# A change to a kernel

A Trainium2 kernel in Tile. Each change is traced through the code before it is run; then its result is given, and at the end why.

## The inputs

From the reference program:

~~~python
D_MODEL = 1024
BATCH = 1
SEQ = 256
DEPTH = 1
D_MIX = D_MODEL
MLSTM_HEADS = 4
MLSTM_DQK = D_MODEL // 16
MLSTM_DV = D_MODEL // 8
GDN_HEADS = 4
GDN_DK = D_MODEL // 8
GDN_DV = D_MODEL // 8
CONV_K = 4
CHUNK = 64
GATE_SOFTCAP = 15.0
ML_QK = MLSTM_HEADS * MLSTM_DQK
ML_V = MLSTM_HEADS * MLSTM_DV
GD_QK = GDN_HEADS * GDN_DK
GD_V = GDN_HEADS * GDN_DV
SPLIT_SIZES = (ML_QK, ML_QK, ML_V, ML_V, MLSTM_HEADS, MLSTM_HEADS,
               GD_QK, GD_QK, GD_V, GD_V, GDN_HEADS, GDN_HEADS)
SPLIT_OFFSETS = tuple(int(o) for o in np.cumsum(SPLIT_SIZES)[:-1])
D_IN_PROJ = int(sum(SPLIT_SIZES))
N_MEM = 256
XA_HEADS = 4
XA_DH = D_MODEL // XA_HEADS
N_EXPERTS = 32
TOP_K = 4
D_EXPERT = D_MODEL
SWIGLU_LIMIT = 7.0
SWIGLU_ALPHA = 1.702
MOE_BLOCK = 256
DEEPNORM_ALPHA = (2.0 * DEPTH) ** 0.25
DEEPNORM_BETA = (8.0 * DEPTH) ** -0.25
LN_EPS = 1e-5
NORM_EPS = 1e-6
kernel_name = 'hybrid_mlstm_gdn_memxattn_moe_deepnorm'
~~~

The reference program's inputs, by name, type and shape:

~~~text
x: float32 [1, 256, 1024]
mem: float32 [1, 256, 1024]
w_in: float32 [1, 1024, 3600]
mlstm_b_i: float32 [1, 4]
mlstm_b_f: float32 [1, 4]
mlstm_norm_w: float32 [1, 512]
gdn_conv_w: float32 [1, 4, 1536]
gdn_a_log: float32 [1, 4]
gdn_dt_bias: float32 [1, 4]
gdn_norm_w: float32 [1, 128]
w_out: float32 [1, 1024, 1024]
ln1_g: float32 [1, 1024]
ln1_b: float32 [1, 1024]
xa_wq: float32 [1, 1024, 1024]
xa_wk: float32 [1, 1024, 1024]
xa_wv: float32 [1, 1024, 1024]
xa_wo: float32 [1, 1024, 1024]
ln2_g: float32 [1, 1024]
ln2_b: float32 [1, 1024]
router_w: float32 [1, 1024, 32]
router_b: float32 [1, 32]
exp_w_gu: float32 [1, 32, 1024, 2048]
exp_b_gu: float32 [1, 32, 2048]
exp_w_down: float32 [1, 32, 1024, 1024]
exp_b_down: float32 [1, 32, 1024]
ln3_g: float32 [1, 1024]
ln3_b: float32 [1, 1024]
~~~

## The kernel

This version passes the check below. Parts that the changes do not touch are left out, as marked.

~~~python
import math
from contextlib import ExitStack
import concourse.bass as bass
import concourse.tile as tile
from concourse import mybir
from concourse.masks import make_identity
from concourse._compat import with_exitstack
F32 = mybir.dt.float32
F32R = mybir.dt.float32r
BF16 = mybir.dt.bfloat16
I32 = mybir.dt.int32
U32 = mybir.dt.uint32
AF = mybir.ActivationFunctionType
ALU = mybir.AluOpType
AX = mybir.AxisListType
P = 128
D = 1024
KT = 8
T = 256
NH = 4
NE = 32
SLOTS = 64
ALPHA = 2.0 ** 0.25
LN_EPS = 1e-5
NORM_EPS = 1e-6
BIG = 1.0e30
OFF = 10000.0
RSQRT_MAGIC = 1597463007.0
C_MLQ, C_MLK, C_MLV, C_MLO = 0, 256, 512, 1024
C_IF, C_GQ, C_GK, C_GV, C_GZ, C_BA = 1536, 1544, 2056, 2568, 3080, 3592
ORDER = "gk0 mv0 gk1 mk0 mq0 gq0 gv0 mo0 mv1 gv1 gz0 gq1 mo1 gz1"
N_WARM3 = 5
RINGS = (6, 3, 6, 5)
WARM = 10
EARLY = 3
SLOTS2 = ("mth", "mtl", "kTh", "kTl", "vmh", "vml")
class Lanes:
    def __init__(self):
        self.now, self.lanes = 0.0, []
    def add(self, gen, delay=0.0):
        self.lanes.append([self.now + delay, gen])
    def run(self, main):
        blocked = None
        while True:
            lane = next((l for l in self.lanes if l[0] <= self.now), None)
            if lane is not None:
                self.step(lane)
            elif blocked is None or blocked():
                blocked = None
                try:
                    got = next(main)
                except StopIteration:
                    return
                if callable(got):
                    blocked = got
                else:
                    self.now += got
            else:
                self.now = min(l[0] for l in self.lanes)
    def step(self, lane):
        try:
            busy, later = next(lane[1])
            self.now += busy
            lane[0] = self.now + later
        except StopIteration:
            self.lanes.remove(lane)
    def drain(self):
        while self.lanes:
            lane = min(self.lanes, key=lambda l: l[0])
            self.now = max(self.now, lane[0])
            self.step(lane)
class Engines:
    def __init__(self, tc):
        self.tc, self.nc, self.ordered = tc, tc.nc, set()
    def __getattr__(self, n):
        e = getattr(self.nc, n)
        return InOrder(self.tc, e) if n in self.ordered else e
class InOrder:
    def __init__(self, tc, eng):
        self.tc, self.eng = tc, eng
    def __getattr__(self, n):
        f = getattr(self.eng, n)
        return lambda *a, **k: self.tc.keep_in_program_order(f(*a, **k))
@with_exitstack
def kernel_body(
    ctx: ExitStack,
    tc: tile.TileContext,
    x, x_t, mem_t, w_in, small, mlstm_norm_w, gdn_norm_w, w_out, ln1_g, ln1_b, xa_wq, xa_wk, xa_wv, xa_wo, ln2_g, ln2_b, ln2_c,
    router_w, router_b, exp_w_gu, exp_b_gu, exp_w_down, exp_b_down, ln3_g, ln3_b,
    out,
    dbg=None,
    n_experts=NE,
    slots=SLOTS,
):
    nc = Engines(tc)
    nc.ordered = {"gpsimd"}
    dbg = dbg or {}
    cst = ctx.enter_context(tc.tile_pool(name="cst", bufs=1, side="left"))
    psp = ctx.enter_context(tc.tile_pool(name="psp", bufs=1, space=bass.MemoryType.PSUM))
    def psum(name):
        return psp.tile([P, 512], F32, tag="tr", name=name, bufs=2)
    def tap(name, ap, sl):
        if name in dbg:
            nc.sync.dma_start(dbg[name][sl], ap)
    ident = cst.tile([P, P], F32, tag="ident", name="ident")
    make_identity(nc, ident)
    rings = [ctx.enter_context(tc.tile_pool(name="ring0", bufs=RINGS[0], side="left"))]
    taken2 = []
    def chunk(name, r=0):
        if r == 2:
            taken2.append(name)
            return at([P, 2048], SLOTS2[(len(taken2) - 1) % 6], name=name)
        return rings[r].tile([P, 2048], F32, tag=f"w{r}", name=name)
    com = ctx.enter_context(tc.tile_pool(name="com", bufs=1, side="left"))
    cw_s = ExitStack()
    cw = cw_s.enter_context(tc.tile_pool(name="cw", bufs=1, side="left"))
    mix_s = ExitStack()
    mix = mix_s.enter_context(tc.tile_pool(name="mix", bufs=1, side="right"))
    def ct(shape, tag, dtype=F32, name=None, bufs=None):
        return com.tile(shape, dtype, tag=tag, name=name or tag, bufs=bufs)
    def wt(shape, tag, dtype=F32, name=None, bufs=None):
        return cw.tile(shape, dtype, tag=tag, name=name or tag, bufs=bufs)
    def ft(shape, tag, dtype=F32, name=None, bufs=None):
        return mix.tile(shape, dtype, tag=tag, name=name or tag, bufs=bufs)
# ... lines 125 to 128 left out
    xs = (ct([P, KT, T], "xth", F32R), ct([P, KT, T], "xtl", F32R))
    xt_in = chunk("xt_in").rearrange("p (k t) -> p k t", k=KT)
    for q in range(4):
        nc.sync.dma_start(xt_in[:, 2 * q:2 * q + 2, :], x_t[q * 256:q * 256 + 256, :].rearrange("(k p) t -> p k t", p=P))
    sml = ft([P, 178], "sml")
    junk0 = ft([P, 1], "junk0")
# ... lines 135 to 146 left out
    class Block:
        def __init__(self, src, c0, name, then=None, rows=None):
            self.src, self.c0, self.name, self.then, self.rows = src, c0, name, then, rows
        def load(self):
            if self.rows is not None:
                self.tv = chunk(self.name).rearrange("p (k c) -> p k c", k=4)
                nc.sync.dma_start(self.tv, self.src[0, self.rows * 512:self.rows * 512 + 512, self.c0:self.c0 + 512]
                                  .rearrange("(k p) c -> p k c", p=P))
                self.parts = [None, None]
                return
            self.tv = chunk(self.name).rearrange("p (k c) -> p k c", k=KT)
            for ks in [slice(k, k + 2) for k in (0, 2, 4, 6)] if self.name == "gk0" else (slice(0, KT),):
                nc.sync.dma_start(self.tv[:, ks, :],
                                  self.src[0, ks.start * P:ks.stop * P, self.c0:self.c0 + 256].rearrange("(k p) c -> p k c", p=P))
            if self.then is not None:
                self.then()
            self.parts = [None, None]
        def split(self, hf):
# ... lines 165 to 167 left out
            hi, lo = both[:, 0], both[:, 1]
            eng = nc.gpsimd if self.name in pool_split and hf == 1 else nc.vector
            for ks in (slice(0, 2), slice(2, 4)) if self.name == "gk0" else (slice(0, 4),):
                src = self.tv[:, hf * 4:hf * 4 + 4][:, ks] if self.rows is None else self.tv[:, :, hf * 256:hf * 256 + 256]
                i = nc.scalar.activation(hi[:, ks], src, AF.Copy)
                j = eng.tensor_sub(lo[:, ks], src, hi[:, ks])
                if self.name == "gk0":
                    pin(i)
# ... lines 176 to 179 left out
    def products(pieces):
# ... lines 181 to 185 left out
        def ahead(i):
            n = blocks.index(pieces[min(i, len(pieces) - 1)]["blk"])
            while loaded[0] < len(blocks) and loaded[0] <= n + RINGS[0] - 2:
                blocks[loaded[0]].load()
                loaded[0] += 1
            while cut[0] < len(pieces) and cut[0] <= i + (2 if i else 1):
                pieces[cut[0]]["blk"].split(pieces[cut[0]]["part"])
                cut[0] += 1
        for n, p in enumerate(pieces):
            blk, hf, fresh = p["blk"], p["hf"], False
            if p["ready"] is not None and not p["ready"]():
                ahead(n - 1)
# ... lines 198 to 204 left out
            for j in p["js"]:
                o = ps[:, j * T:j * T + T]
                js = slice(j * P, j * P + P)
                for k4 in range(4):
                    k = hf * 4 + k4
                    kx = k if blk.rows is None else k4
                    if p["feat"]:
                        a = (wh[:, k4, js], wl[:, k4, js], xh[:, kx, :], xl[:, kx, :])
                    else:
                        a = (xh[:, kx, js], xl[:, kx, js], wh[:, k4, :], wl[:, k4, :])
                    nc.tensor.matmul(o, a[0], a[2], start=fresh, stop=False, skip_group_check=True)
                    fresh = False
                    nc.tensor.matmul(o, a[0], a[3], start=False, stop=False, skip_group_check=True)
                    nc.tensor.matmul(o, a[1], a[2], start=False, stop=(k == KT - 1), skip_group_check=True)
                    if p["fine"]:
                        yield 0.32
# ... lines 221 to 224 left out
    def pp(name):
        return psp.tile([P, 512], F32, tag="pp", name=name, bufs=2)
    def sv(name):
        return psp.tile([P, 512], F32, tag="sv", name=name, bufs=4)
    def transpose_split(src, c, xs, bank=psum, qs=(0, 1), later=0.0):
        for q in qs:
            ps = bank("ps_tr")
            pv = ps.rearrange("p (k t) -> p k t", k=4)
            for i in range(4):
                k = q * 4 + i
                nc.tensor.transpose(pv[:, i, :], src[:, k * P:k * P + P], ident)
            nc.scalar.activation(xs[0][:, q * 4:q * 4 + 4, c * P:c * P + P], pv, AF.Copy)
            nc.vector.tensor_sub(xs[1][:, q * 4:q * 4 + 4, c * P:c * P + P], pv,
                                 xs[0][:, q * 4:q * 4 + 4, c * P:c * P + P])
            yield 0.86, later
    def xs_pair(tag="xt"):
        return (ct([P, KT, T], tag + "h", F32R), ct([P, KT, T], tag + "l", F32R))
    def rsqrt(o, a, t):
        nc.vector.tensor_scalar(t.bitcast(I32), a.bitcast(I32), 1, None, ALU.logical_shift_right)
        nc.vector.tensor_scalar(o.bitcast(I32), t.bitcast(I32), -1.0, RSQRT_MAGIC, ALU.mult, ALU.add)
        for _ in range(3):
            nc.vector.tensor_tensor(t, o, o, ALU.mult)
            nc.vector.scalar_tensor_tensor(t, a, -0.5, t, ALU.mult, ALU.mult)
            nc.vector.scalar_tensor_tensor(o, t, 1.5, o, ALU.add, ALU.mult)
    def rsqrt_from(o, a, s, t):
        nc.vector.reciprocal(o, s)
        nc.vector.tensor_tensor(t, o, o, ALU.mult)
        nc.vector.scalar_tensor_tensor(t, a, -0.5, t, ALU.mult, ALU.mult)
        nc.vector.scalar_tensor_tensor(o, t, 1.5, o, ALU.add, ALU.mult)
    def v4(a):
        return a.rearrange("p (h s) -> p h s", h=NH)
    def bc2(m):
        return m.unsqueeze(1).to_broadcast([P, 2, P])
    def bc4(m):
        return m.unsqueeze(1).to_broadcast([P, NH, P])
    done = set()
    def wait(*flags):
        while not all(f in done for f in flags):
            yield 0.0, 0.4
# ... lines 264 to 290 left out
    RA = ft([64, T], "RA")
    RD = ft([64, T], "RD")
    RB = ft([32, T], "RB")
    RC = ft([64, P], "RC")
# ... lines 295 to 305 left out
    for _ in range(WARM):
# ... lines 307 to 389 left out
    def conv_silu(ps, blk, o):
        y = ft([P, T], "cv_y", bufs=2)
        s = ft([P, T], "cv_s", bufs=2)
        nc.scalar.activation(y, ps, AF.Copy, scale=convw[:, 3, blk:blk + 1])
        for sh in range(1, 4):
            nc.vector.scalar_tensor_tensor(y[:, sh:T], ps[:, 0:T - sh], convw[:, 3 - sh, blk:blk + 1], y[:, sh:T],
                                           ALU.mult, ALU.add)
        nc.scalar.activation(s, y, AF.Tanh)
        nc.vector.scalar_tensor_tensor(o, s, 1.0, y, ALU.add, ALU.mult)
# ... lines 399 to 538 left out
    XY = [(ft([P, 2, 2, P], f"X{c}"), ft([P, 2, 2, P], f"Y{c}")) for c in range(2)]
    def solve_start():
        for c in range(2):
            for t in XY[c]:
                yield 0.0, 2.4
                nc.gpsimd.tensor_copy(t.rearrange("p a r s -> p (a r) s"), bc4(ident))
    def solve(c):
        nn = Nm[c]
        X, Y = XY[c]
        def diag(t, lv, pr=None):
            b = 2 ** lv
            n = P // (2 * b)
            v = t[:, 0, 0, :] if pr is None else t[:, 0, pr, :]
            part = list(v.ap[0])
            return bass.AP(tensor=v.tensor, offset=v.offset,
                           ap=[part, [2 * b, n if pr is not None else 2 * n], [2 * P + b, 2], [1, b]])
        def packed(ps, lv):
            return ps.rearrange("p (m two b) -> p m two b", two=2, b=2 ** lv)
# ... lines 557 to 597 left out
    def um(c, h):
        return XY[c][h % 2][:, 1, h // 2, :]
# ... lines 600 to 604 left out
    pin(nc.scalar.dma_start(mnw, mlstm_norm_w.to_broadcast([P, 512])))
    def head_out(c, po_h, dn, gate, col0, hs, flags):
        k = len(hs)
        ss = ft([P, 4], "ho_s", bufs=2)
# ... lines 609 to 686 left out
    def post_mt(dst, sc, flag):
        def lane(ps):
            nc.scalar.activation(dst.rearrange("p j t -> p (j t)"), ps, AF.Copy, scale=sc)
            yield 0.0, 0.6
            done.add(flag)
        return lane
    def post_mv(j):
        def lane(ps):
            for c in range(2):
                nc.scalar.activation(mv[c][:, 2 * j:2 * j + 2, 0:P],
                                     ps[:, c * T:c * T + T].rearrange("p (h d) -> p h d", h=2), AF.Copy)
            yield 0.0, 0.6
            done.add(f"mv{j}")
        return lane
    def post_mo(j):
        def lane(ps):
            js = slice(j * 256, j * 256 + 256)
            nc.gpsimd.tensor_scalar(mnw[:, js], mnw[:, js], 0.5, None, ALU.mult)
            for c in range(2):
                nc.scalar.activation(og[c][:, js], ps[:, c * T:c * T + T], AF.Tanh, scale=0.5)
                nc.vector.scalar_tensor_tensor(og[c][:, js], og[c][:, js], 1.0, mnw[:, js], ALU.add, ALU.mult)
            yield 0.0, 1.0
            done.add(f"mo{j}")
        return lane
# ... lines 711 to 754 left out
    def mixed_transposed(q, flags):
        for c in range(2):
            yield from wait(*[(f, c) for f in flags])
            if not ms:
                ms.append(rings[0].tile([P, KT, T], F32R, tag="w0", name="msh"))
                ms.append(msl)
            yield from transpose_split(mixed[c], c, ms, qs=(q,))
        yield 0.0, 0.6
        done.add(("mixed", q))
# ... lines 764 to 772 left out
    def piece(blk, hf, xs_, feat, after=(), ready=None, bank=pp, js=(0, 1)):
        jobs.append(dict(blk=blk, hf=hf, part=hf, key=blk, xs=xs_, feat=feat, after=after, ready=ready, bank=bank, js=js,
                         fine=False))
    def job(src, c0, name, xs_, feat, post, ready=None, then=None, bank=pp):
        blk = Block(src, c0, name, then)
        piece(blk, 0, xs_, feat, ready=ready, bank=bank)
        piece(blk, 1, xs_, feat, (post,))
# ... lines 780 to 790 left out
    for i, n in enumerate(ORDER.split()):
        c0, feat, post = of_x[n]
        job(w_in, c0 + int(n[2]) * 256, n, lambda: xs, feat, post,
            then=(lambda: nc.sync.dma_start(x2d, x[0].rearrange("(c p) f -> p c f", p=P))) if i == 7 else None)
    def bcast(src, tag):
        t = ct([P, D], tag)
        pin(nc.scalar.dma_start(t, src.to_broadcast([P, D])))
        return t
    def post_res(j, st, cs=(0, 1)):
        def lane(ps):
            js = slice(j * 256, j * 256 + 256)
            for c in cs:
                nc.vector.scalar_tensor_tensor(x_sb[c][:, js], x_sb[c][:, js], ALPHA, ps[:, c * T:c * T + T], ALU.mult, ALU.add)
                nc.vector.bn_stats(st[:, c, j, :], x_sb[c][:, js])
                done.add(("res", id(st), j, c))
            yield 0.0, 0.7 * len(cs)
        return lane
# ... lines 808 to 837 left out
    rings.append(ctx.enter_context(tc.tile_pool(name="ring1", bufs=RINGS[1], side="right", reuse_waits="tile")))
    rings.append(None)
    att = ctx.enter_context(tc.tile_pool(name="att", bufs=1, side="right", reuse_waits="tile"))
    def at(shape, tag, dtype=F32, name=None, bufs=None):
        return att.tile(shape, dtype, tag=tag, name=name or tag, bufs=bufs)
# ... lines 843 to 848 left out
    slot_of = [1] * RINGS[1] + [0] * EARLY + [2, 2, 2, 2, 0, 2, 2, 0, 0] + [3] * RINGS[3]
    weights, n_loaded, last_load = {}, [0], []
    def gu_src(e, k):
        return exp_w_gu[0, e, k * P:k * P + P, :]
    def prefetch(n):
        while n_loaded[0] < min(n, len(loads)):
            kind, e, i = loads[n_loaded[0]]
            t = chunk(f"{kind}{e}_{i}", slot_of[n_loaded[0] % len(slot_of)])
            n_loaded[0] += 1
            weights[kind, e, i] = t
            if kind == "gu":
                nc.sync.dma_start(t, gu_src(e, i))
            elif e < n_experts - 2:
                nc.sync.dma_start(t.rearrange("p (k f) -> p k f", k=2),
                                  exp_w_down[0, e, i * 256:i * 256 + 256, :].rearrange("(k p) f -> p k f", p=P))
            else:
                tv = t.rearrange("p (o k f) -> p o k f", o=2, k=KT)
                src = exp_w_down[0, e].rearrange("(k p) (o f) -> p o k f", p=P, o=2)[:, :, :, i * P:i * P + P]
                for ks in (slice(0, 4), slice(4, 8)) if (e, i) == (n_experts - 1, 3) else (slice(0, KT),):
                    for o in range(2):
                        last_load[:] = [nc.sync.dma_start(tv[:, o, ks], src[:, o, ks])]
# ... lines 870 to 882 left out
    def x1_transposed():
        for c in range(2):
            yield from wait(("x1", c))
            tap("x1", x_sb[c], slice(c * P, c * P + P))
            if c == 0:
                xs1.extend(xs_pair())
            yield from transpose_split(x_sb[c], c, xs1, later=0.8)
        yield 0.0, 0.6
        done.add("x1t")
    def in_parts(parts, ps):
        nc.scalar.activation(parts[0], ps, AF.Copy)
        nc.vector.tensor_sub(parts[1], ps, parts[0])
    def product_in_parts(o, a, b, start, stop):
        for i, (u, v) in enumerate(((0, 0), (0, 1), (1, 0))):
            nc.tensor.matmul(o, a[u], b[v], start=start and i == 0, stop=stop and i == 2)
    def post_km(j):
        def lane(ps):
            in_parts([a[:, 2 * j:2 * j + 2, :].rearrange("p j t -> p (j t)") for a in kTm], ps)
            yield 0.0, 0.6
            done.add(f"km{j}")
        return lane
    def post_vm(j):
        def lane(ps):
            in_parts([a[:, :, j * 256:j * 256 + 256] for a in vm], ps.rearrange("p (c t) -> p c t", c=2))
            yield 0.0, 0.6
            done.add(f"vm{j}")
        return lane
# ... lines 910 to 971 left out
    def piece_xo(hf, j, c=None):
        js = (0, 1) if c is None else (c,)
        ready = (lambda: all(f"o{h}" in done for h in (2 * hf, 2 * hf + 1)))
        jobs.append(dict(blk=wxo[hf][j // 2], hf=hf, part=j % 2, key=("wxo", j), xs=lambda: oth[hf], feat=False,
                         after=(post_res(j, st2, js),) if hf else (), ready=ready, bank=pp if j < 2 else sv, js=js, fine=True))
# ... lines 977 to 984 left out
        for src, tag in ((ln2_g, "lng"), (ln2_b, "lnb")):
# ... lines 986 to 1003 left out
    rw = at([P, KT, NE], "rw")
# ... lines 1005 to 1009 left out
    iom = at([P, SLOTS], "iom")
    nc.gpsimd.iota(iom, pattern=[[1, SLOTS]], base=int(-OFF), channel_multiplier=0, allow_small_or_imprecise_dtypes=True)
    ioe = at([P, NE], "ioe")
    nc.gpsimd.iota(ioe, pattern=[[1, NE]], base=0, channel_multiplier=0, allow_small_or_imprecise_dtypes=True)
    before = at([P, P], "before")
    ones1 = at([P, 1], "ones1")
    nc.gpsimd.memset(before, 1.0)
    nc.gpsimd.memset(ones1, 1.0)
    nc.gpsimd.affine_select(before, before, pattern=[[1, P]], compare_op=ALU.is_gt, fill=0.0, base=0, channel_multiplier=-1)
    sf = at([P, 2, NE], "sf")
    v8 = at([P, 2, 8], "v8")
    lgs = []
    rank = at([P, 2, NE], "rank")
    def one_hot(name):
        return at([P, 2, T], "pT", name=name, bufs=2)[:, 0].rearrange("p (c j s) -> p c j s", c=2, j=2)
# ... lines 1025 to 1028 left out
    def router_start():
# ... lines 1030 to 1032 left out
        for i in (1, 0):
            g = rw if i == 0 else gb[:, 1].rearrange("p (k e) -> p k e", k=KT)
            nc.gpsimd.tensor_tensor(g, rw, lnc[:, i, :].unsqueeze(2).to_broadcast([P, KT, NE]), ALU.mult)
            nc.vector.tensor_reduce(part[:, i], g.rearrange("p k e -> p e k"), AX.X, ALU.add)
        yield 0.0, 4.0
        ps = sv("ps_lb")
        nc.tensor.matmul(ps[:, 0:2 * NE], ones1.to_broadcast([P, P]), part.rearrange("p i e -> p (i e)"), start=True, stop=True)
        yield 0.2, 0.2
        nc.scalar.activation(sums[:, 0], ps[:, 0:NE], AF.Copy)
        nc.vector.tensor_tensor(sums[:, 1], ps[:, NE:2 * NE], rb, ALU.add)
    def logits(c, j):
        yield from wait(("res", id(st2), j, c))
        if not pl:
            pl.extend([sv("ps_l0"), sv("ps_l1")])
        pt = psum("ps_tr")
        pv = pt[:, 0:2 * P].rearrange("p (i t) -> p i t", i=2)
        for i in range(2):
            nc.tensor.transpose(pv[:, i, :], x_sb[c][:, (2 * j + i) * P:(2 * j + i) * P + P], ident)
        nT = at([P, 2, T], "pr", name="xT", bufs=2)[:, 0].rearrange("p (i t) -> p i t", i=2)
        nc.scalar.activation(nT, pv, AF.Copy)
        yield 0.22, 0.9
        for i in range(2):
            k = 2 * j + i
            nc.tensor.matmul(pl[c][:, 0:NE], nT[:, i, :], rw[:, k, :], start=(n_l[c] == 0), stop=(n_l[c] == KT - 1))
            n_l[c] += 1
        yield 0.43, 0.0
    def norm2(c):
# ... lines 1060 to 1095 left out
        nc.vector.tensor_tensor(eq, ioe.unsqueeze(2).to_broadcast([P, NE, 4]),
                                f8[:, 0:4].unsqueeze(1).to_broadcast([P, NE, 4]), ALU.is_equal)
        nc.vector.tensor_reduce(sf[:, c], eq, AX.X, ALU.add)
        if c == 1:
# ... lines 1100 to 1102 left out
        if c == 1:
            yield from wait(("rank", 0))
        pr_ = sv("ps_r")
        if c == 1:
            nc.tensor.matmul(pr_[:, 0:NE], ones1.to_broadcast([P, P]), sf[:, 0], start=True, stop=False)
        nc.tensor.matmul(pr_[:, 0:NE], before, sf[:, c], start=(c == 0), stop=True)
        yield 0.3, 0.2
        nc.vector.scalar_tensor_tensor(rank[:, c], sf[:, c], -OFF, pr_[:, 0:NE], ALU.mult, ALU.add)
        if not oh0:
            oh0.append(one_hot("oh0"))
        nc.vector.tensor_tensor(oh0[0][:, c], iom.unsqueeze(1).to_broadcast([P, 2, SLOTS]),
                                rank[:, c, 0:2].unsqueeze(2).to_broadcast([P, 2, SLOTS]), ALU.is_equal)
        done.add(("rank", c))
        yield 0.0, 0.5
        while n_l[1] < KT:
            yield 0.0, 0.2
        if not px0:
            px0.extend([psum("ps_x0"), psum("ps_x1")])
        for q in range(2):
            gather_tile(px0[q], c, oh0[0], 4 * q, 4)
            yield 0.86, 0.0
    def keep_warm():
        ps = sv("ps_warm")
        while ("rank", 1) not in done:
            nc.tensor.matmul(ps[:, 0:P], ident, ident, start=True, stop=True)
            yield 0.21, 0.0
    def gather_tile(ps, c, oh, k0, n):
        ohc = oh[:, c].rearrange("p j s -> p (j s)") if len(oh.shape) == 4 else oh[:, c]
        pv = ps.rearrange("p (k s) -> p k s", k=n)
        for k in range(n):
            nc.tensor.matmul(pv[:, k, :], x_sb[c][:, (k0 + k) * P:(k0 + k) * P + P], ohc, start=(c == 0 and k == 0),
                             stop=(c == 1), skip_group_check=True)
    junk = at([P, 1], "junk")
    lanes.add(router_start())
# ... lines 1137 to 1142 left out
    rings.append(ctx.enter_context(tc.tile_pool(name="ring3", bufs=RINGS[3], side="left", reuse_waits="tile")))
    moe = ctx.enter_context(tc.tile_pool(name="moe", bufs=1, side="left"))
    def mt(shape, tag, dtype=F32, name=None, bufs=None):
        return moe.tile(shape, dtype, tag=tag, name=name or tag, bufs=bufs)
    prefetch(len(slot_of))
    nc.ordered = {"gpsimd", "tensor", "scalar"}
    lanes.add(keep_warm())
    lanes.drain()
    nc.ordered = {"gpsimd"}
    biases = ct([P, 2, 512], "lnb", name="biases")
    bgf = biases[:, 0]
    bdn = biases[0:64, 1]
    nc.sync.dma_start(bgf, exp_b_gu[0].rearrange("e (q f) -> (e q) f", f=512))
    for h in range(2):
        nc.sync.dma_start(bdn[h * 32:h * 32 + 32, :], exp_b_down[0, :, h * 512:h * 512 + 512])
    bgh, bgl = (at([P, 512], "pr", F32R, n, bufs=2) for n in ("bgh", "bgl"))
    nc.scalar.activation(bgh, bgf, AF.Copy)
    nc.gpsimd.tensor_sub(bgl, bgf, bgh)
    idal = at([P, P], "before", name="idal")
    nc.gpsimd.tensor_scalar(idal, ident, ALPHA, None, ALU.mult)
    xe_t = []
    def xe_of(b):
        if b == len(xe_t):
            xe_t.append(ct([P, KT, P], ("lng", "lnb")[b], name="xe"))
        return xe_t[b]
    def slots_of(banks, b):
        for q, ps in enumerate(banks):
            nc.scalar.activation(xe_of(b)[:, q * 4:q * 4 + 4, :], ps.rearrange("p (k s) -> p k s", k=4), AF.Copy)
    slots_of(px0, 0)
    G = at([P, 2, 2, NE], "eq", name="G")
    Gh = at([P, 2, NE], "sums", name="Gh")
    def expert_gates():
        ex = lgs[0]
        gs = mt([P, 2, 1], "gs")
        for c in range(2):
            nc.vector.tensor_scalar(ex[:, c], ex[:, c], v8[:, c, 0:1], None, ALU.subtract)
        nc.scalar.activation(ex, ex, AF.Exp)
        nc.vector.tensor_tensor(ex, ex, sf, ALU.mult)
        nc.vector.tensor_reduce(gs, ex, AX.X, ALU.add)
        nc.vector.reciprocal(gs, gs)
        nc.vector.tensor_tensor(G[:, :, 0, :], ex, gs.to_broadcast([P, 2, NE]), ALU.mult)
        nc.vector.tensor_scalar(Gh, G[:, :, 0, :], 0.5, None, ALU.mult)
        nc.vector.tensor_copy(G[:, :, 1, :], G[:, :, 0, :])
    def counts():
        pcn = psum("ps_cn")
        for c in range(2):
            nc.tensor.matmul(pcn[0:1, 0:NE], ones1, sf[:, c], start=(c == 0), stop=(c == 1))
        cnt = mt([1, 1], "cnt")
        cnt_i = mt([1, 1], "cnt_i", I32)
        nc.vector.tensor_reduce(cnt, pcn[0:1, 0:NE], AX.X, ALU.max)
        nc.vector.tensor_copy(cnt_i, cnt)
        return cnt_i
    acc = []
    def gates_transposed():
        pgt = psum("ps_gt")
        for c in range(2):
            nc.tensor.transpose(pgt[0:64, c * P:c * P + P], G[:, c].rearrange("p a e -> p (a e)"), ident)
        GT = at([P, T], "rw", name="GT")
        nc.vector.tensor_copy(GT[0:64], pgt[0:64, 0:T])
        return GT
    def acc_start():
        acc.extend([sv(f"acc{c}{h}") for h in range(2)] for c in range(2))
        for c in range(2):
            for h in range(2):
                pin(nc.tensor.matmul(acc[c][h], GT[h * 32:h * 32 + 32, c * P:c * P + P], bdn[h * 32:h * 32 + 32, :],
                                     start=True, stop=False, skip_group_check=True))
    def acc_residual():
        for c in range(2):
            for h in range(2):
                nc.tensor.matmul(acc[c][h], idal, x_sb[c][:, h * 512:h * 512 + 512], start=False, stop=False,
                                 skip_group_check=True)
    def gather(p, b):
        oh = one_hot("oh")
        for c in range(2):
            for j in range(2):
                nc.vector.tensor_scalar(oh[:, c, j], iom, rank[:, c, 2 * p + j:2 * p + j + 1], None, ALU.is_equal)
        banks = [psum("ps_x0"), psum("ps_x1")]
        for q in range(2):
            for c in range(2):
                gather_tile(banks[q], c, oh, 4 * q, 4)
        slots_of(banks, b)
    def scatter_weights(rk, gh, gp):
        og_ = one_hot("ohg")
        for c in range(2):
            for j in range(2):
                nc.vector.tensor_scalar(og_[:, c, j], iom, rk[c][j], gh[c][j], ALU.is_equal, ALU.mult)
        ps = psum("ps_gp")
        for c in range(2):
            nc.tensor.transpose(ps[:, c * P:c * P + P], og_[:, c].rearrange("p a s -> p (a s)"), ident)
        nc.vector.tensor_copy(gp, ps[:, 0:T])
    def weights_of(es, gp):
        return scatter_weights(*([[a[:, c, e:e + 1] for e in es] for c in range(2)] for a in (rank, Gh)), gp)
    act = []
    def gate_up(sel, xe, w, fills={}, in_order=False):
        pgu = [psp.tile([P, 512], F32, tag="pp", name=n, bufs=2) for n in ("ps_glu", "ps_lin")]
        bs = at([P, 2, T], "pT", F32R, "bs", bufs=2)[:, 0]
        nc.scalar.activation(bs.rearrange("p (q s) -> p q s", q=4), sel.unsqueeze(2).to_broadcast([P, 4, 64]), AF.Copy)
        for k in range(KT):
            for i in range(2):
                for h in range(2):
                    c0 = i * 1024 + h * 512
                    first = nc.tensor.matmul(pgu[i][h * 64:h * 64 + 64, :], xe[:, k, :], w[k][:, c0:c0 + 512],
                                             start=(k == 0), stop=False, skip_group_check=True)
                    if in_order and k == 0:
                        pin(first)
            if k in fills:
                fills[k]()
        for i in range(2):
            for n, bias in enumerate((bgh, bgl)):
                nc.tensor.matmul(pgu[i], bs[:, i * P:i * P + P], bias, start=False, stop=(n == 1), skip_group_check=True)
        if not act:
            ay = ct([P, 2, D], "xtl", name="ay")
            act.extend((ct([P, 4, 512], "xth", name="glu"), ay[:, 0].rearrange("p (j c s) -> p j c s", j=2, c=4),
                        ay[:, 1].rearrange("p (h f) -> p h f", h=2)))
        gl, th, li = (act[0][:, i, :] for i in range(3))
        nc.vector.tensor_scalar(gl, pgu[0], 7.0, None, ALU.min)
        nc.scalar.activation(th, gl, AF.Tanh, scale=0.851)
        nc.vector.tensor_scalar(li, pgu[1], 7.0, -7.0, ALU.min, ALU.max)
        nc.vector.scalar_tensor_tensor(li, li, 1.0, gl, ALU.add, ALU.mult)
        nc.vector.scalar_tensor_tensor(li, th, 1.0, li, ALU.add, ALU.mult)
    def act_transposed(b):
        ps = psum("ps_at")
        pv = ps.rearrange("p (c s) -> p c s", c=4)
        for c in range(4):
            nc.tensor.transpose(pv[:, c, :], act[0][:, 2, c * P:c * P + P], ident)
        nc.scalar.activation(act[1][:, b], pv, AF.Copy)
    def scatter_pair(gps):
        for c in range(2):
            for h in range(2):
                nc.tensor.matmul(acc[c][h], gps[h][:, c * P:c * P + P], act[2][:, h, :], start=False, stop=False,
                                 skip_group_check=True)
    def rows_of(b, h):
        return slice((h ^ b) * 64, (h ^ b) * 64 + 64)
    def down_rows(b, w, y=None):
        py = psum("ps_y")
        for kt in range(KT):
            f, c = kt // 4, kt % 4
            for h in range(2):
                nc.tensor.matmul(py[rows_of(b, h), :], act[1][:, b, c, f * 64:f * 64 + 64],
                                 w[kt // 2][:, (kt % 2) * 1024 + h * 512:(kt % 2) * 1024 + h * 512 + 512],
                                 start=(kt == 0), stop=(kt == KT - 1), skip_group_check=True)
        if y is None:
            nc.vector.tensor_copy(act[2][rows_of(b, 0), 0, :], py[rows_of(b, 0), :])
            nc.scalar.activation(act[2][rows_of(b, 1), 1, :], py[rows_of(b, 1), :], AF.Copy)
        else:
            nc.vector.tensor_copy(y, py)
    def w_of(kind, e, n):
        return [weights[kind, e, i] for i in range(n)]
    def gate_up_of(e, **kw):
        gate_up(ident[:, 4 * e:4 * e + 4], xe_t[e // 2 % 2][:, :, e % 2 * 64:e % 2 * 64 + 64], w_of("gu", e, KT), **kw)
    def rows_of_norm3(i):
        for h in range(2):
            ps = psum("ps_gb3")
            nc.tensor.matmul(ps, ident[0:4, 2 * i + h:2 * i + h + 1].to_broadcast([4, P]), act[0][0:4, 3], start=True, stop=True)
            nc.scalar.activation(gb3[:, i, h * 512:h * 512 + 512], ps, AF.Copy)
    last = n_experts - 1
    n_pairs = n_experts // 2
    def weights_half(p, i):
        if i == 0:
            gp = at([P, 2, T], "qT", name="gp")
            gps[:] = [gp[:, j] for j in range(2)]
        weights_of(((2 * p, 2 * p + 1), (2 * p + 1, 2 * p))[i], gps[i])
    gps = []
    nc.ordered = {"gpsimd", "tensor"}
    for p in range(n_pairs):
        a, b = 2 * p, 2 * p + 1
        final = p == n_pairs - 1
        prefetch(24 * (p + 2) - 2)
        if p == 1:
            for i, src in enumerate((ln3_g, ln3_b)):
                nc.sync.dma_start(act[0][2 * i:2 * i + 2, 3, :], src[0].rearrange("(h f) -> h f", h=2))
        if final:
            nc.ordered = {"gpsimd", "tensor", "vector", "scalar"}
        gate_up_of(a, in_order=p == 0)
        if p == 0:
            expert_gates()
            cnt_i = counts()
            GT = gates_transposed()
            acc_start()
            acc_residual()
            act_transposed(0)
        else:
            down_rows(1, w_of("dn", a - 1, 4))
            act_transposed(0)
            scatter_pair(gps)
        if not final:
            gate_up_of(b)
            gather(p + 1, (p + 1) % 2)
            weights_half(p, 0)
            down_rows(0, w_of("dn", a, 4))
            weights_half(p, 1)
            act_transposed(1)
        else:
            gb3 = rings[0].tile([P, 2, D], F32, tag="w0", name="gb3")
            fills = {}
            for i in range(2):
                fills[2 + i] = lambda i=i: weights_half(p, i)
                fills[4 + i] = lambda i=i: rows_of_norm3(i)
            gate_up_of(b, fills=fills)
    def down_columns(b, i):
        cs = slice(i * P, i * P + P)
        w = weights["dn", last - 1 + b, i].rearrange("p (o k f) -> p o k f", o=2, k=KT)
        rows = [rows_of(b, h) for h in range(2)]
        py = [psum("ps_y"), pp("ps_y")]
        for kt in range(KT):
            f, c = kt // 4, kt % 4
            for h in range(2):
                nc.tensor.matmul(py[h][rows[h], 0:P], act[1][:, b, c, f * 64:f * 64 + 64], w[:, h, kt, :],
                                 start=(kt == 0), stop=(kt == KT - 1), skip_group_check=True)
        nc.vector.tensor_copy(act[2][rows[0], 0, cs], py[0][rows[0], 0:P])
        nc.scalar.activation(act[2][rows[1], 1, cs], py[1][rows[1], 0:P], AF.Copy)
    def scatter_columns(i):
        cs = slice(i * P, i * P + P)
        for h in range(2):
            for c in range(2):
                nc.tensor.matmul(acc[c][h][:, cs], gps[h][:, c * P:c * P + P], act[2][:, h, cs], start=False, stop=(i == 3),
                                 skip_group_check=True)
    def stats_columns(i):
        for h in range(2):
            for c in range(2):
                nc.vector.bn_stats(st3[:, c, i * 2 + h, :], acc[c][h][:, i * P:i * P + P])
    down_columns(0, 0)
    ps = psum("ps_warm")
    for _ in range(N_WARM3):
        nc.tensor.matmul(ps[:, 0:P], ident, ident, start=True, stop=True)
    act_transposed(1)
    down_columns(1, 0)
    down_columns(0, 1)
    scatter_columns(0)
    nc.ordered = {"gpsimd"}
    taken = [slot_of[(n_loaded[0] - 1 - i) % len(slot_of)] for i in range(5)] + [0]
    spare = [r for r in range(4) for _ in range(RINGS[r] - taken.count(r))]
    def w_chunk(src, name, r):
        t = chunk(name, r)
        nc.sync.dma_start(t if len(src.shape) == 2 else t.rearrange("p (k f) -> p k f", k=2), src)
        return t
    with tc.issue_after(last_load[0].ins):
        cnt_v = nc.values_load(cnt_i, min_val=0, max_val=T)
    with tc.If(cnt_v > SLOTS):
        with tc.For_i(0, n_experts) as e:
            wg2 = [w_chunk(exp_w_gu[0, bass.ds(e, 1), k * P:k * P + P, :].rearrange("o p f -> (o p) f"), f"ov_gu{k}", spare[k])
                   for k in range(KT)]
            wd2 = [w_chunk(exp_w_down[0, bass.ds(e, 1), i * 256:i * 256 + 256, :].rearrange("o (k p) f -> p (o k) f", p=P),
                           f"ov_dn{i}", spare[KT + i]) for i in range(4)]
            rk0 = mt([P, 2], "ov_rk0")
            gh0 = mt([P, 2], "ov_gh0")
            bs0 = mt([P, 4], "ov_bs0")
            for c in range(2):
                nc.vector.tensor_copy(rk0[:, c:c + 1], rank[:, c, bass.ds(e, 1)])
                nc.vector.tensor_copy(gh0[:, c:c + 1], Gh[:, c, bass.ds(e, 1)])
            nc.vector.tensor_copy(bs0, ident[:, bass.ds(e * 4, 4)])
            for rnd in range(1, T // SLOTS):
                rk_ = mt([P, 2], "ov_rk")
                nc.vector.tensor_scalar(rk_, rk0, -float(rnd * SLOTS), None, ALU.add)
                ohr = at([P, 2, SLOTS], "before", name="ov_oh")
                ps = psum("ps_x")
                for c in range(2):
                    nc.vector.tensor_scalar(ohr[:, c], iom, rk_[:, c:c + 1], None, ALU.is_equal)
                    gather_tile(ps, c, ohr, 0, KT)
                xe2 = xe_t[n_pairs % 2][:, :, 0:64]
                nc.scalar.activation(xe2, ps.rearrange("p (k s) -> p k s", k=KT), AF.Copy)
                gp2 = at([P, T], "rw", name="ov_gp")
                scatter_weights(*([[a[:, c:c + 1]] * 2 for c in range(2)] for a in (rk_, gh0)), gp2)
                gate_up(bs0, xe2, wg2)
                act_transposed(0)
                y2 = act[0][:, 0, :]
                down_rows(0, wd2, y2)
                for c in range(2):
                    for h in range(2):
                        nc.tensor.matmul(acc[c][h], gp2[h * 64:h * 64 + 64, c * P:c * P + P], y2[h * 64:h * 64 + 64, :],
                                         start=False, stop=False, skip_group_check=True)
    st3 = act[0][:, 0, 0:96].rearrange("p (c n s) -> p c n s", c=2, n=8)
    mv3 = mt([P, 2, 2], "mv3")
    va3, rs3, rt3, nm3, nr3, sd3 = (mt([P, 2, 1], n) for n in ("va3", "rs3", "rt3", "nm3", "nr3", "sd3"))
    nc.ordered = {"gpsimd", "tensor", "vector", "scalar"}
    nc.scalar.activation(junk, eps, AF.Sqrt)
    stats_columns(0)
    for i in range(1, 4):
        if i > 1:
            down_columns(0, i)
            scatter_columns(i - 1)
            stats_columns(i - 1)
        down_columns(1, i)
    scatter_columns(3)
    stats_columns(3)
    for c in range(2):
        nc.vector.bn_aggr(mv3[:, c, :], st3[:, c].rearrange("p a b -> p (a b)"))
    nc.vector.tensor_scalar(nm3, mv3[:, :, 0:1], -1.0, None, ALU.mult)
    nc.vector.tensor_scalar(va3, mv3[:, :, 1:2], LN_EPS, None, ALU.add)
    o3 = ct([P, 2, D], "xth", name="o3")
    hs = [slice(h * 512, h * 512 + 512) for h in range(2)]
    def store(c, h):
        (nc.sync, nc.scalar)[h].dma_start(out[0, c * P:c * P + P, hs[h]], o3[:, c, hs[h]])
    nc.scalar.activation(sd3, mv3[:, :, 1:2], AF.Sqrt, bias=eps)
    for h in range(2):
        nc.scalar.activation(o3[:, 0, hs[h]], acc[0][h], AF.Identity, bias=nm3[:, 0])
        nc.gpsimd.tensor_tensor(o3[:, 0, hs[h]], o3[:, 0, hs[h]], gb3[:, 0, hs[h]], ALU.mult)
    nc.vector.scalar_tensor_tensor(o3[:, 1, hs[0]], acc[1][0], mv3[:, 1, 0:1], gb3[:, 0, hs[0]], ALU.subtract, ALU.mult)
    rsqrt_from(rs3, va3, sd3, rt3)
    nc.vector.tensor_tensor(nr3, nm3, rs3, ALU.mult)
    nc.scalar.activation(o3[:, 1, hs[1]], acc[1][1], AF.Identity, bias=nr3[:, 1], scale=rs3[:, 1])
    nc.vector.scalar_tensor_tensor(o3[:, 1, hs[0]], o3[:, 1, hs[0]], rs3[:, 1], gb3[:, 1, hs[0]], ALU.mult, ALU.add)
    store(1, 0)
# ... lines 1446 to 1452 left out
_INS = ['x', 'x_t', 'mem_t', 'w_in', 'small', 'mlstm_norm_w', 'gdn_norm_w', 'w_out', 'ln1_g', 'ln1_b', 'xa_wq',
        'xa_wk', 'xa_wv', 'xa_wo', 'ln2_g', 'ln2_b', 'ln2_c', 'router_w', 'router_b', 'exp_w_gu', 'exp_b_gu', 'exp_w_down',
        'exp_b_down', 'ln3_g', 'ln3_b']
_OUTS = [((1, 256, 1024), 'float32')]
def _layouts(inputs):
    import numpy as _np
    a = {n: _np.asarray(v) for n, v in inputs.items()}
    w = a["w_in"][0]
# ... lines 1461 to 1471 left out
def kernel(**inputs):
    import numpy as _np
    import concourse.bacc as _bacc
    import concourse.tile as _tile
    from concourse import mybir as _mybir
    from concourse.bass_utils import run_bass_kernel_spmd as _run
    nc = _bacc.Bacc("TRN2", target_bir_lowering=False, num_devices=1)
    arrays, args = {}, []
    for name, a in _layouts(inputs).items():
        arrays[f"in_{name}_dram"] = a
        args.append(nc.dram_tensor(f"in_{name}_dram", a.shape, _mybir.dt.from_np(a.dtype), kind="ExternalInput").ap())
    for i, (shape, dtype) in enumerate(_OUTS):
        dt = _mybir.dt.from_np(_np.dtype(dtype))
        args.append(nc.dram_tensor(f"out_{i}_dram", shape, dt, kind="ExternalOutput").ap())
    with _tile.TileContext(nc) as tc:
        kernel_body(tc, *args)
    r = _run(nc, [arrays], core_ids=[0])
    got = tuple(r.results[0][f"out_{i}_dram"] for i in range(len(_OUTS)))
    return got[0]
~~~

## The check

Each version is built for the chip and then run in the instruction-level simulator with its race detector on. The run must end, and the outputs must be finite and agree with the reference within bounds. A version can fail by a data race, a semaphore race, a deadlock, NaN or inf, wrong values, a read of memory that it has not written, or a refusal by the build. The simulator fills memory that was never written with NaN and refuses most reads of bytes that still belong to an earlier tile. Tile gives a tile its slot at its first write; tiles of one tag take their slots in the order in which the code first writes them, while other ready work may be reordered; a deadlock over slots is found when the kernel is built.

## Change 1, to the kernel above

~~~diff
--- before.py
+++ after.py
@@ -33,6 +33,7 @@
 RINGS = (6, 3, 6, 5)
 WARM = 10
 EARLY = 3
+OVERFLOW_AT = 9
 SLOTS2 = ("mth", "mtl", "kTh", "kTl", "vmh", "vml")
 class Lanes:
     def __init__(self):
@@ -1238,10 +1239,11 @@
         bs = at([P, 2, T], "pT", F32R, "bs", bufs=2)[:, 0]
         nc.scalar.activation(bs.rearrange("p (q s) -> p q s", q=4), sel.unsqueeze(2).to_broadcast([P, 4, 64]), AF.Copy)
         for k in range(KT):
+            wk = w(k)
             for i in range(2):
                 for h in range(2):
                     c0 = i * 1024 + h * 512
-                    first = nc.tensor.matmul(pgu[i][h * 64:h * 64 + 64, :], xe[:, k, :], w[k][:, c0:c0 + 512],
+                    first = nc.tensor.matmul(pgu[i][h * 64:h * 64 + 64, :], xe[:, k, :], wk[:, c0:c0 + 512],
                                              start=(k == 0), stop=False, skip_group_check=True)
                     if in_order and k == 0:
                         pin(first)
@@ -1277,19 +1279,20 @@
         py = psum("ps_y")
         for kt in range(KT):
             f, c = kt // 4, kt % 4
+            wk = w(kt // 2) if kt % 2 == 0 else wk
             for h in range(2):
                 nc.tensor.matmul(py[rows_of(b, h), :], act[1][:, b, c, f * 64:f * 64 + 64],
-                                 w[kt // 2][:, (kt % 2) * 1024 + h * 512:(kt % 2) * 1024 + h * 512 + 512],
+                                 wk[:, (kt % 2) * 1024 + h * 512:(kt % 2) * 1024 + h * 512 + 512],
                                  start=(kt == 0), stop=(kt == KT - 1), skip_group_check=True)
         if y is None:
             nc.vector.tensor_copy(act[2][rows_of(b, 0), 0, :], py[rows_of(b, 0), :])
             nc.scalar.activation(act[2][rows_of(b, 1), 1, :], py[rows_of(b, 1), :], AF.Copy)
         else:
             nc.vector.tensor_copy(y, py)
-    def w_of(kind, e, n):
-        return [weights[kind, e, i] for i in range(n)]
+    def w_of(kind, e):
+        return lambda i: weights[kind, e, i]
     def gate_up_of(e, **kw):
-        gate_up(ident[:, 4 * e:4 * e + 4], xe_t[e // 2 % 2][:, :, e % 2 * 64:e % 2 * 64 + 64], w_of("gu", e, KT), **kw)
+        gate_up(ident[:, 4 * e:4 * e + 4], xe_t[e // 2 % 2][:, :, e % 2 * 64:e % 2 * 64 + 64], w_of("gu", e), **kw)
     def rows_of_norm3(i):
         for h in range(2):
             ps = psum("ps_gb3")
@@ -1297,6 +1300,45 @@
             nc.scalar.activation(gb3[:, i, h * 512:h * 512 + 512], ps, AF.Copy)
     last = n_experts - 1
     n_pairs = n_experts // 2
+    def overflow(p):
+        spare = [slot_of[(n_loaded[0] + i) % len(slot_of)] for i in range(2)]
+        def w_chunk(src, name, i):
+            t = chunk(name, spare[i % 2])
+            nc.gpsimd.dma_start(t if len(src.shape) == 2 else t.rearrange("p (k f) -> p k f", k=2), src)
+            return t
+        cnt_v = nc.values_load(cnt_i, min_val=0, max_val=T)
+        with tc.If(cnt_v > SLOTS):
+            with tc.For_i(0, n_experts) as e:
+                rk0 = mt([P, 2], "ov_rk0")
+                gh0 = mt([P, 2], "ov_gh0")
+                bs0 = mt([P, 4], "ov_bs0")
+                for c in range(2):
+                    nc.vector.tensor_copy(rk0[:, c:c + 1], rank[:, c, bass.ds(e, 1)])
+                    nc.vector.tensor_copy(gh0[:, c:c + 1], Gh[:, c, bass.ds(e, 1)])
+                nc.vector.tensor_copy(bs0, ident[:, bass.ds(e * 4, 4)])
+                for rnd in range(1, T // SLOTS):
+                    rk_ = mt([P, 2], "ov_rk")
+                    nc.vector.tensor_scalar(rk_, rk0, -float(rnd * SLOTS), None, ALU.add)
+                    ohr = at([P, 2, SLOTS], "before", name="ov_oh")
+                    ps = psum("ps_x")
+                    for c in range(2):
+                        nc.vector.tensor_scalar(ohr[:, c], iom, rk_[:, c:c + 1], None, ALU.is_equal)
+                        gather_tile(ps, c, ohr, 0, KT)
+                    xe2 = xe_t[p % 2][:, :, 0:64]
+                    nc.scalar.activation(xe2, ps.rearrange("p (k s) -> p k s", k=KT), AF.Copy)
+                    gp2 = at([P, T], "rw", name="ov_gp")
+                    scatter_weights(*([[a[:, c:c + 1]] * 2 for c in range(2)] for a in (rk_, gh0)), gp2)
+                    gate_up(bs0, xe2, lambda k: w_chunk(
+                        exp_w_gu[0, bass.ds(e, 1), k * P:k * P + P, :].rearrange("o p f -> (o p) f"), f"ov_gu{k}", k))
+                    act_transposed(0)
+                    y2 = act[0][:, 0, :]
+                    down_rows(0, lambda i: w_chunk(
+                        exp_w_down[0, bass.ds(e, 1), i * 256:i * 256 + 256, :].rearrange("o (k p) f -> p (o k) f", p=P),
+                        f"ov_dn{i}", i), y2)
+                    for c in range(2):
+                        for h in range(2):
+                            nc.tensor.matmul(acc[c][h], gp2[h * 64:h * 64 + 64, c * P:c * P + P], y2[h * 64:h * 64 + 64, :],
+                                             start=False, stop=False, skip_group_check=True)
     def weights_half(p, i):
         if i == 0:
             gp = at([P, 2, T], "qT", name="gp")
@@ -1307,7 +1349,7 @@
     for p in range(n_pairs):
         a, b = 2 * p, 2 * p + 1
         final = p == n_pairs - 1
-        prefetch(24 * (p + 2) - 2)
+        prefetch(24 * (p + 2) - 2 if p != OVERFLOW_AT else 24 * p + 36)
         if p == 1:
             for i, src in enumerate((ln3_g, ln3_b)):
                 nc.sync.dma_start(act[0][2 * i:2 * i + 2, 3, :], src[0].rearrange("(h f) -> h f", h=2))
@@ -1318,20 +1360,24 @@
             expert_gates()
             cnt_i = counts()
             GT = gates_transposed()
-            acc_start()
-            acc_residual()
-            act_transposed(0)
+            gate_up_of(b, fills={1: lambda: act_transposed(0)})
         else:
-            down_rows(1, w_of("dn", a - 1, 4))
+            down_rows(1, w_of("dn", a - 1))
             act_transposed(0)
             scatter_pair(gps)
         if not final:
-            gate_up_of(b)
+            if p:
+                gate_up_of(b)
             gather(p + 1, (p + 1) % 2)
             weights_half(p, 0)
-            down_rows(0, w_of("dn", a, 4))
+            down_rows(0, w_of("dn", a))
             weights_half(p, 1)
             act_transposed(1)
+            if p == 0:
+                acc_start()
+                acc_residual()
+            if p == OVERFLOW_AT:
+                overflow(p)
         else:
             gb3 = rings[0].tile([P, 2, D], F32, tag="w0", name="gb3")
             fills = {}
@@ -1369,48 +1415,6 @@
     down_columns(1, 0)
     down_columns(0, 1)
     scatter_columns(0)
-    nc.ordered = {"gpsimd"}
-    taken = [slot_of[(n_loaded[0] - 1 - i) % len(slot_of)] for i in range(5)] + [0]
-    spare = [r for r in range(4) for _ in range(RINGS[r] - taken.count(r))]
-    def w_chunk(src, name, r):
-        t = chunk(name, r)
-        nc.sync.dma_start(t if len(src.shape) == 2 else t.rearrange("p (k f) -> p k f", k=2), src)
-        return t
-    with tc.issue_after(last_load[0].ins):
-        cnt_v = nc.values_load(cnt_i, min_val=0, max_val=T)
-    with tc.If(cnt_v > SLOTS):
-        with tc.For_i(0, n_experts) as e:
-            wg2 = [w_chunk(exp_w_gu[0, bass.ds(e, 1), k * P:k * P + P, :].rearrange("o p f -> (o p) f"), f"ov_gu{k}", spare[k])
-                   for k in range(KT)]
-            wd2 = [w_chunk(exp_w_down[0, bass.ds(e, 1), i * 256:i * 256 + 256, :].rearrange("o (k p) f -> p (o k) f", p=P),
-                           f"ov_dn{i}", spare[KT + i]) for i in range(4)]
-            rk0 = mt([P, 2], "ov_rk0")
-            gh0 = mt([P, 2], "ov_gh0")
-            bs0 = mt([P, 4], "ov_bs0")
-            for c in range(2):
-                nc.vector.tensor_copy(rk0[:, c:c + 1], rank[:, c, bass.ds(e, 1)])
-                nc.vector.tensor_copy(gh0[:, c:c + 1], Gh[:, c, bass.ds(e, 1)])
-            nc.vector.tensor_copy(bs0, ident[:, bass.ds(e * 4, 4)])
-            for rnd in range(1, T // SLOTS):
-                rk_ = mt([P, 2], "ov_rk")
-                nc.vector.tensor_scalar(rk_, rk0, -float(rnd * SLOTS), None, ALU.add)
-                ohr = at([P, 2, SLOTS], "before", name="ov_oh")
-                ps = psum("ps_x")
-                for c in range(2):
-                    nc.vector.tensor_scalar(ohr[:, c], iom, rk_[:, c:c + 1], None, ALU.is_equal)
-                    gather_tile(ps, c, ohr, 0, KT)
-                xe2 = xe_t[n_pairs % 2][:, :, 0:64]
-                nc.scalar.activation(xe2, ps.rearrange("p (k s) -> p k s", k=KT), AF.Copy)
-                gp2 = at([P, T], "rw", name="ov_gp")
-                scatter_weights(*([[a[:, c:c + 1]] * 2 for c in range(2)] for a in (rk_, gh0)), gp2)
-                gate_up(bs0, xe2, wg2)
-                act_transposed(0)
-                y2 = act[0][:, 0, :]
-                down_rows(0, wd2, y2)
-                for c in range(2):
-                    for h in range(2):
-                        nc.tensor.matmul(acc[c][h], gp2[h * 64:h * 64 + 64, c * P:c * P + P], y2[h * 64:h * 64 + 64, :],
-                                         start=False, stop=False, skip_group_check=True)
     st3 = act[0][:, 0, 0:96].rearrange("p (c n s) -> p c n s", c=2, n=8)
     mv3 = mt([P, 2, 2], "mv3")
     va3, rs3, rt3, nm3, nr3, sd3 = (mt([P, 2, 1], n) for n in ("va3", "rs3", "rt3", "nm3", "nr3", "sd3"))
~~~

### Trace

1. The diff, hunk by hunk.
 - `OVERFLOW_AT = 9` is a new constant.
 - `gate_up` takes a callable: `wk = w(k)` for k = 0..7. `down_rows` calls `w(kt // 2)` at even kt. `w_of` returns a lambda over `weights`.
 - `overflow(p)` is new. It has `spare` of two rings, loads on gpsimd, and the old If/For body with per-round weight loads. Tags: w0, SLOTS2, "before", "rw", "pT", "tr", "pp", ov_*.
 - The prefetch limit at p = 9 is 252 instead of 262.
 - At p = 0, `gate_up_of(b)` follows `gates_transposed` directly, with `act_transposed(0)` as fill 1. `acc_start` and `acc_residual` move to the end of pair 0.
 - `overflow(p)` is called at the end of pair 9, and the old block after the loop is removed.

2. Callable weights. `w(k)` is called once per k and `wk` serves four matmuls. In `down_rows`, kt = 0 calls w(0), kt = 1 reuses it, kt = 2 calls w(1), and kt = 6 calls w(3). `wk` is bound before its first reuse. For the normal experts the same tiles are read as before. This closes.

3. Pair 0. Does `gate_up_of(b)` overwrite expert a's result before it is transposed? `act_transposed(0)` runs in the fill after k = 1, and the writes to `gl`, `th`, `li` come after the k loop. So `act[0][:, 2]` still holds a at the transpose. `act` exists because `gate_up_of(a)` ran first. `ps_at` has tag tr and the open groups have tag pp, so they hold different banks. This closes.

4. Pair 0, the accumulators. `acc_start` writes all four sv banks with start=True and `acc_residual` adds after it. The first `scatter_pair` is in pair 1, so nothing is added earlier. GT (tag "rw") and `idal` (tag "before") are not reallocated until `overflow`, which is at pair 9. `bdn` stays in "lnb". This closes.

5. Values that must survive `overflow(9)`.
 - `act[1][:, 1]` holds expert 19 for `down_rows(1)` of pair 10. The overflow writes `act[1][:, 0]` only, which `down_rows(0)` has already read.
 - `act[2]` is untouched, because y is given.
 - `act[0][:, 3]` holds the ln3 rows, and the overflow writes indices 0..2.
 - `gps` lives in "qT", untouched.
 - xe2 is `xe_t[9 % 2]`, i.e. tile 1. Experts 18 and 19 read tile 1 earlier, and `gather(10, 0)` filled tile 0.
 Values and indices hold here.

6. Ring arithmetic. `slot_of` is [1]*3 + [0]*3 + [2,2,2,2,0,2,2,0,0] + [3]*5, length 20: three of ring 1, six of ring 0, six of ring 2, five of ring 3. By the end of pair 9 in program order the matmuls have consumed 20 experts of gate/up (160 chunks) and 19 of down (76), which is 236. With 252 loads issued, 16 are unread. The line building `loads` is left out, but whatever its order, at least 16 of the 252 are unread. Twenty slots therefore leave four, and the limit 24p + 36 appears chosen for that.

7. Which slots are those? 252 % 20 = 12, so `spare` = [slot_of[12], slot_of[13]] = [2, 0]. With loads in order of use, the held ones are 236..251. Their positions 16..19 and 0..11 give rings 3,3,3,3,1,1,1,0,0,0,2,2,2,2,0,2. Ring 0 holds 4 of 6, leaving 2 free. Ring 2 holds 5 of 6, leaving 1 free.

8. Ring 0 in the overflow. `rings[0].tile(..., tag="w0")` has one tag with six slots. Chunk k = 1 takes a free slot, k = 3 the other, and k = 5 waits until the matmuls of k = 1 release theirs. These releases happen inside the body. Ring 0 can recycle.

9. Ring 2 in the overflow: can one free slot also be recycled? `chunk` with r == 2 does `taken2.append(name)` and returns `at([P, 2048], SLOTS2[(len(taken2) - 1) % 6])`. That is six distinct tags with one slot each, chosen in rotation when the code is traced. Freeing one tag's slot does not serve another tag.

10. The counts. Ring 2 takes loads at positions 6, 7, 8, 9, 11, 12 of each 20. Loads 0..239 make 72 entries (indices 0..71). Loads 246, 247, 248, 249, 251 make indices 72..76, on mth, mtl, kTh, kTl, vmh. The first overflow chunk of ring 2 (k = 0) is index 77, 77 % 6 = 5, tag vml. Its previous holder is load 232 (index 71), already consumed. The second (k = 2) is index 78, 78 % 6 = 0, tag mth, held by load 246.

11. Is load 246 read before the overflow? In order of use, loads 236..243 are gate/up of expert 20, 244..247 are down of 19 and 248..255 gate/up of 21. So 246 is a down chunk of 19, read by `down_rows(1, w_of("dn", a - 1))` in pair 10. Were each pair's 24 loads grouped, 246 would be a chunk of pair 10's gate/up. Both readers are traced after `overflow(9)`.

12. Could the scheduler run that reader before the overflow finishes? `nc.ordered` contains "tensor", so pair 10's matmuls keep their code order among themselves. The reader also writes a tile of tag tr or pp, and those are first written in code order. The overflow's own `ps_glu` and `ps_lin`, and later `ps_y`, come first. The If body is scheduled as a unit as well. So the reader of load 246 cannot precede it.

13. The cycle: overflow chunk k = 2 needs the slot mth. That slot is released only by pair 10's matmuls on load 246. Those stand behind the overflow's matmuls, and the k = 2 matmul among them waits for the chunk. Load 246 cannot come second, since it is first written before the overflow chunk in the same tag. The If's condition does not matter, since slots are assigned for the body at build.

14. Does the removed block show the same shape? Its `spare` also contained ring 2. Loads number 32 × 12 = 384, and its last five positions are 19, 0, 1, 2, 3, i.e. rings 3, 1, 1, 1, 0. No ring 2 tag was held, so rotation over all six was safe. At pair 9 five of six are held, which is the difference.

15. Remaining places. The gpsimd DMAs copy fp32 to fp32 into SBUF, legal for that queue. "rw" and "before" have no later user of their old content. The removed reset of `nc.ordered` leaves the tensor queue in order, and the tail sets it again.

16. Weighing: data flow, the buffers of step 5 and pair 0 hold. The certain fault is the slot wait on tag mth, independent of schedule and met while the kernel is built, before any race or value could be seen. The forecast is a deadlock over slots.

Verdict before the run: it deadlocks (chance of passing: 4 in 100).

### Result

The version deadlocked.

~~~text
DeadlockException: Deadlock detected!
Tile xe_3831 (needed by I-3832, InstActivation from kernel.py::1171) is waiting for a slot of tag 'lnb' of pool 'com' (bufs=1); all of that tag's slots are held by biases_3621.
Tile ps_gp_3840 (needed by I-3841, InstMatmult from kernel.py::84) is waiting for a slot of tag 'tr' of pool 'psp' (bufs=2); all of that tag's slots are held by ps_x0_3813, ps_x1_3814.
Tile bs_3942 (needed by I-3943, InstActivation from kernel.py::1240) is waiting for a slot of tag 'pT' of pool 'att' (bufs=2); all of that tag's slots are held by ohg_3835, ohg_3863.
Tile gu3_4_3664 (needed by I-3665, InstDMACopy from kernel.py::861) is waiting for a slot of tag 'w0' of pool 'ring0' (bufs=6); all of that tag's slots are held by dn0_0_3363, gu2_5_3642, gu2_6_3644, gu2_7_3646, gu3_0_3656, gu3_3_3662.
Tile gu3_5_3666 (needed by I-3667, InstDMACopy from kernel.py::861) is waiting for a slot of tag 'w3' of pool 'ring3' (bufs=5); all of that tag's slots are held by dn0_1_3524, dn0_2_3526, dn0_3_3528, gu2_0_3530, gu2_1_3532.
Tile dn2_2_3676 (needed by I-3677, InstDMACopy from kernel.py::863) is waiting for a slot of tag 'w1' of pool 'ring1' (bufs=3); all of that tag's slots are held by gu2_2_3636, gu2_3_3638, gu2_4_3640.
Tile gu4_4_3890 (needed by I-3891, InstDMACopy from kernel.py::861) is waiting for a slot of tag 'mth' of pool 'att' (bufs=1); all of that tag's slots are held by dn1_0_3648.
Tile gu4_5_3892 (needed by I-3893, InstDMACopy from kernel.py::861) is waiting for a slot of tag 'mtl' of pool 'att' (bufs=1); all of that tag's slots are held by dn1_1_3650.
Tile gu4_6_3894 (needed by I-3895, InstDMACopy from kernel.py::861) is waiting for a slot of tag 'kTh' of pool 'att' (bufs=1); all of that tag's slots are held by dn1_2_3652.
Tile gu4_7_3896 (needed by I-3897, InstDMACopy from kernel.py::861) is waiting for a slot of tag 'kTl' of pool 'att' (bufs=1); all of that tag's slots are held by dn1_3_3654.
[cut]
~~~

## Trying a fix

`xe_3831` is the 'lnb' tile of `gather(1, 1)`; `biases_3621` holds that single slot. Its half `bdn` is last read in `acc_start`, which the change moved behind that gather. `ps_x0_3813` and `ps_x1_3814` therefore stay unread, `ps_gp_3840` gets no 'tr' bank, and the ordered tensor queue never reaches `acc_start`. Step 4 missed this reuse. The loads listed follow; the message is cut. `acc_start` must precede the gather; after `gate_up_of(b)` keeps the new order.

Steps 9 to 13 found a second slot fault. The names in the message (`dn1_0` in mth, `gu4_4` next) likely put two loads outside `loads`: 234..251 are unread, so exactly two slots are free. SLOTS2's next tag, vml, is one; rotation then asks for mth. Overflow chunks must reuse the free tag.

~~~diff
--- before.py
+++ after.py
@@ -1304,5 +1304,6 @@
         spare = [slot_of[(n_loaded[0] + i) % len(slot_of)] for i in range(2)]
         def w_chunk(src, name, i):
-            t = chunk(name, spare[i % 2])
+            r = spare[i % 2]
+            t = at([P, 2048], SLOTS2[len(taken2) % 6], name=name) if r == 2 else chunk(name, r)
             nc.gpsimd.dma_start(t if len(src.shape) == 2 else t.rearrange("p (k f) -> p k f", k=2), src)
             return t
@@ -1362,4 +1363,5 @@
             GT = gates_transposed()
             gate_up_of(b, fills={1: lambda: act_transposed(0)})
+            acc_start()
         else:
             down_rows(1, w_of("dn", a - 1))
@@ -1375,5 +1377,4 @@
             act_transposed(1)
             if p == 0:
-                acc_start()
                 acc_residual()
             if p == OVERFLOW_AT:
~~~

With `acc_start` before `gather(1, 1)`, `bdn` has its last read ahead of the new 'lnb' tile. In the overflow, even chunks recycle vml and odd ones the single free w0 slot; each is released by matmuls ahead of the next request. `taken2` stays at 77, so load 252 resumes on vml. The remaining risk is the ordered tensor and gpsimd queues inside the If and For bodies, which the removed block did not order, and dynamic loads on gpsimd. Chance of passing: 71 in 100.

The patched version deadlocked.

~~~text
DeadlockException: Deadlock detected!
Tile ov_gu1_6074 (needed by I-6010, BassTileConditionalBlock from kernel.py::1311) is waiting for a slot of tag 'w0' of pool 'ring0' (bufs=6); only 5 of that tag's slots are held (by dn19_1_5790, dn19_2_5792, dn19_3_5794, gu20_0_5584, gu21_4_5804), but this control-flow block can't start until as many are free as its body uses.
Tile dn20_1_6427 (needed by I-6428, InstDMACopy from kernel.py::863) is waiting for a slot of tag 'w3' of pool 'ring3' (bufs=5); all of that tag's slots are held by gu20_1_5586, gu20_2_5588, gu20_3_5590, gu20_4_5780, gu20_5_5782.
Tile gu22_2_6437 (needed by I-6438, InstDMACopy from kernel.py::861) is waiting for a slot of tag 'w1' of pool 'ring1' (bufs=3); all of that tag's slots are held by dn19_0_5788, gu20_6_5784, gu20_7_5786.
[cut]
~~~

### A second try, on top of the first

The first fault is gone: the build gets past pair 0 and now stops at the overflow's conditional block. The first patch fell short for `ov_gu1_6074`. Its argument that odd chunks could recycle one free 'w0' slot was wrong: the message says that the block starts only when as many slots are free as its body uses. Five of six are held, by `dn19_1`, `dn19_2`, `dn19_3`, `gu20_0` and `gu21_4`, all read in pair 10, behind the block. The body likely uses several, since a tag with six buffers lets it hold several chunks. The message is cut.

The repair needs two tags of one slot each. A limit of 24p + 35 = 251 leaves load 251 for later, so vmh and vml, last held by loads 231 and 232, are both free.

~~~diff
--- before.py
+++ after.py
@@ -1302,8 +1302,6 @@
     n_pairs = n_experts // 2
     def overflow(p):
-        spare = [slot_of[(n_loaded[0] + i) % len(slot_of)] for i in range(2)]
         def w_chunk(src, name, i):
-            r = spare[i % 2]
-            t = at([P, 2048], SLOTS2[len(taken2) % 6], name=name) if r == 2 else chunk(name, r)
+            t = at([P, 2048], SLOTS2[(len(taken2) + i % 2) % 6], name=name)
             nc.gpsimd.dma_start(t if len(src.shape) == 2 else t.rearrange("p (k f) -> p k f", k=2), src)
             return t
@@ -1351,5 +1349,5 @@
         a, b = 2 * p, 2 * p + 1
         final = p == n_pairs - 1
-        prefetch(24 * (p + 2) - 2 if p != OVERFLOW_AT else 24 * p + 36)
+        prefetch(24 * (p + 2) - 2 if p != OVERFLOW_AT else 24 * p + 35)
         if p == 1:
             for i, src in enumerate((ln3_g, ln3_b)):
~~~

After 251 loads `taken2` has 76 entries, so chunks alternate between indices 4 and 5, vmh and vml. Their old contents, two down chunks of expert 18, are read before the block. Each tag has one slot, so the body can use no more than is free, and loads 251 and 252 take the same tags afterwards. Remaining risks are the body's other tags with two buffers, ordered queues inside the block, and values not yet checked by any run. Chance of passing: 77 in 100.

The patched version passed the check.

The run confirms that both slot faults that the messages report are gone and that the outputs agree; it was not on a chip, and the check does not print whether the If's body ran. The patch cures them for the check. It gives up one early load, the use of ring 0 for overflow chunks and the late `acc_start`. The offset of two loads was inferred from names in the messages, as `loads` is left out. vmh and vml are free for `OVERFLOW_AT = 9`; another value needs a recount. In the first try, "must precede the gather" is too strict: it would be enough for `acc_start` to stand ahead of the transposes into `ps_gp`, the first tensor work that waits on the new 'lnb' tile. Its "which the removed block did not order" is false for gpsimd, since the removed code set `nc.ordered = {"gpsimd"}`; only the tensor queue is newly ordered in the body. In the second try, two tags of one slot each are one choice: a block can also start where a tag with more slots has enough of them free.

## Why change 1 failed

A single-slot tag is freed only by its tile's last use, here the last read of `bdn`, as the code and the first message show. Before the change, `acc_start()` stood ahead of the gather, which protected "lnb".

The second message gives a second rule: a control-flow block starts only when each tag has as many free slots as its body uses for tiles that do not hold one yet. Recycling inside the body does not lower that need to one in a tag with several slots. The removed block stood after the loop, where the rings were free enough.

On a chip. The build stops while the instructions are being ordered, so no program exists and nothing reaches a chip.

The trace in hindsight. The forecast of a deadlock was right, but for another cause: steps 9 to 13 decided it on "mth", while the first message stops in pair 0.

Step 4, "`bdn` stays in "lnb". This closes", is false: `xe_of(1)` asks for that slot before `acc_start`. Step 16, "pair 0 hold", falls with it.

The tile names of the messages place `dn0_0` at load 14, so two chunks are likely loaded apart. In step 6, "leave four" is then two: 18 loads, 234 to 251, are unread. In step 7, "236..251" is then 234 to 251, and "Ring 0 holds 4 of 6" is 5, as the second message shows. Step 8, "k = 3 the other", has no other slot, and "Ring 0 can recycle" does not let the block start. In step 11, "a down chunk of 19" is `gu21_0`. Step 14 counted 384 loads where likely 382 count.

The "mth" clash of steps 10 to 13 survives the recount, but no run tested it alone: the first try already took it out. The patched version takes vmh and vml instead.

To carry over. When a reader of a tile is moved later on an in-order engine, find the tile that takes over its slot, under whatever name it shares the tag, and check that no work on that engine ahead of the moved reader depends on that tile. For a control-flow block, count the slots that its body uses in each tag, less those that its tiles already hold (here `acc`), against those free when it starts.
